# A change to a kernel

A Trainium2 kernel in raw Bass. Each change is traced through the code before it is run; then its result is given, and at the end why.

## The inputs

From the reference program:

~~~python
D_MODEL = 1024
BATCH = 1
SEQ = 1024
DEPTH = 1
D_MIX = D_MODEL
D_CONV = D_MIX // 2
CONV_GROUPS = 8
D_GLA = D_MIX - D_CONV
GLA_HEADS = 4
HEAD_V = D_GLA // GLA_HEADS
HEAD_K = HEAD_V // 2
D_GLA_K = GLA_HEADS * HEAD_K
GATE_RANK = 16
GATE_NORMALIZER = 16.0
CHUNK = 64
D_FF = 2816
CONV_WIDTH = 3
EPS = 1e-6
SPLIT_SIZES = (D_CONV, D_CONV, D_CONV,
               D_GLA_K, D_GLA_K, D_GLA, D_GLA,
               GATE_RANK, GATE_RANK)
D_IN = sum(SPLIT_SIZES)
N_MIXERS = 2
RMS_EPS = 1e-6
MLA_HEADS = 8
QK_NOPE_DIM = 128
QK_ROPE_DIM = 64
V_HEAD_DIM = 128
Q_LORA_RANK = 384
KV_LORA_RANK = 256
ROPE_THETA = 10000.0
Q_BLOCK = 128
MLA_WIDTH = MLA_HEADS * V_HEAD_DIM
MLA_QK_DIM = QK_NOPE_DIM + QK_ROPE_DIM
MLA_IN_WIDTH = Q_LORA_RANK + KV_LORA_RANK + QK_ROPE_DIM + MLA_WIDTH
HYENA_WIDTH = D_MODEL
HYENA_ORDER = 2
SHORT_CONV = 3
POS_EMB_DIM = 33
POS_BANDS = (POS_EMB_DIM - 1) // 2
FILTER_HIDDEN = 64
N_DIRS = 2
DECAY_TARGET = 1e-2
FAST_DECAY_PCT = 0.3
def setup_inputs(seed=0):
    out = dict(first_inputs(seed))
    for name, value in second_inputs(seed + 1).items():
        if name != "x":
            out[name + "_2"] = value
    return out
def setup_inputs(seed=0):
    import zlib
    import numpy as np
    out = dict(_drawn_inputs(seed))
    spreads = {}
    factors = {'gate_bias_fwd': 4.613,
     'gate_bias_bwd': 4.299,
     'l0_norm_2': 8.0,
     'l0_q_norm_2': 8.0,
     'l0_kv_norm_2': 8.0,
     'final_norm_2': 5.9}
    for name, (base, spread) in spreads.items():
        noise = np.random.default_rng([zlib.crc32(name.encode()), seed]).standard_normal(out[name].shape)
        drawn = base * np.exp(spread * noise) if base else spread * noise
        out[name] = jnp.asarray(drawn.astype(out[name].dtype))
    for name, factor in factors.items():
        out[name] = (out[name] * factor).astype(out[name].dtype)
    return out
~~~

## The kernel

This version passes the check below. Parts that the changes do not touch are left out, as marked.

~~~python
from contextlib import ExitStack
import concourse.bass as bass
from concourse import mybir
ACT = mybir.ActivationFunctionType
ALU = mybir.AluOpType
AX = mybir.AxisListType
F32 = mybir.dt.float32
F32R = mybir.dt.float32r
U8 = mybir.dt.uint8
P = 128
T = 1024
HT = 512
D = 1024
KT = D // P
# ... lines 15 to 17 left out
HEADS = 4
CH = 64
NCH = T // CH
DMA = 16
EPS = 1e-6
MH = 8
ROPE = 64
QR, KVR = 384, 256
# ... lines 26 to 31 left out
U_OUT = 25
U_FF = 33
U_LOOP = U_FF + 4
# ... lines 35 to 41 left out
C_HN = C_CN + CT
C_BIAS = C_HN + 1
# ... lines 44 to 47 left out
def block_kernel(nc, xT, w_units, cols, w_gate, cos_t, sin_t, ident_t, mask_t, outT):
    ctx = ExitStack()
    with ctx:
        def sem(name):
            return ctx.enter_context(nc.semaphore(name))
        def sb(name, shape, dt=F32):
            return ctx.enter_context(nc.sbuf_tensor(name, shape, dt))
# ... lines 55 to 60 left out
        gates = nc.dram_tensor("gates", (MH, P, T), F32, kind="Internal").ap()
        heads = nc.dram_tensor("heads", (MH, P, T), F32, kind="Internal").ap()
# ... lines 63 to 69 stand in the diff
        wl = sb("wl", [P, RING, 8, P], F32R)
        rstd = sb("rstd", [P, T])
        root = sb("root", [P, T])
        sq = sb("sq", [P, 2, T])
        stat = sb("stat", [P, 4, 4])
        xin, = over(("xin", [P, KT, T], F32))
        spill, sgo, gc, gb, conv, prod = over(
            ("spill", [P, 3, T], F32), ("sgo", [P, T], F32), ("gc", [P, T], F32), ("gb", [P, T], F32),
            ("conv", [P, T], F32), ("prod", [P, T + 2], F32))
        qd, kd, vt, _s, scf, scb, ty, qk1 = over(
            ("qd", [P, T], F32), ("kd", [P, T], F32), ("vt", [P, T], F32), ("pad1", [P, T], F32),
            ("scf", [P, HT], F32), ("scb", [P, HT], F32), ("ty", [P, T], F32), ("qk1", [P, 2, T], F32))
        yo, = over(("yo", [P, KT, T], F32))
# ... lines 83 to 87 left out
        ybh, ybl, qk0, ko, kot, vv, spv1 = over(
# ... lines 89 to 98 left out
        _y, _z, spv0, sc0, dec = over(
# ... lines 100 to 104 left out
        kph, kpl, cost, sint, cl, cq, acc = over(
            ("kph", [P, T], F32R), ("kpl", [P, T], F32R), ("cost", [P, T], F32), ("sint", [P, T], F32),
            ("cl", [P, CT, T], F32R), ("cq", [P, CT, T], F32), ("acc", [P, T], F32))
        _a, _b, knh, knl, rope, qhi = over(
            ("pad6", [P, 4, T], F32), ("pad7", [P, CT, T], F32), ("knh", [P, 2, T], F32R),
            ("knl", [P, 2, T], F32R), ("rope", [P, 2, HT], F32), ("qhi", [P, HT], F32R))
# ... lines 111 to 116 stand in the diff
            return psum[:, 2 * n:2 * n + 2, :].rearrange("p a b -> p (a b)")
        def head_parts(k):
# ... lines 119 to 128 left out
        unit_done = sem("unit_done")
        col_in, const_in, x_in = sem("col_in"), sem("const_in"), [sem(f"x_in{k}") for k in range(KT)]
        ones_set, m01_set, pad_set = sem("ones_set"), sem("m01_set"), sem("pad_set")
        mask_set = sem("mask_set")
        h_hi, h_lo, sq_ready, sq_used = sem("h_hi"), sem("h_lo"), sem("sq_ready"), sem("sq_used")
        root_ready, rstd_ready, evac = sem("root_ready"), sem("rstd_ready"), sem("evac")
        go_silu, spilled = sem("go_silu"), [sem(f"spilled{j}") for j in range(3)]
        gate_done, gate_fn, la_ready, cum_ready = sem("gate_done"), sem("gate_fn"), sem("la_ready"), sem("cum_ready")
        prod_ready, conv_mid, conv_sum = sem("prod_ready"), sem("conv_mid"), sem("conv_sum")
        ya_hi, ya_lo = sem("ya_hi"), sem("ya_lo")
        q_in, k_in, v_in, g_in = sem("q_in"), sem("k_in"), sem("v_in"), sem("g_in")
        exp_q, exp_k, to_last, exp_last = sem("exp_q"), sem("exp_k"), sem("to_last"), sem("exp_last")
        qi_ready, ki_ready, to_first = sem("qi_ready"), sem("ki_ready"), sem("to_first")
        kout_ready = sem("kout_ready")
        kt_done, vt_done, kot_ready, vv_ready = sem("kt_done"), sem("vt_done"), sem("kot_ready"), sem("vv_ready")
        kv_done, state_step, sc_done, sc_masked = sem("kv_done"), sem("state_step"), sem("sc_done"), sem("sc_masked")
        sc_ready, o_done, osq_ready, osum_done = sem("sc_ready"), sem("o_done"), sem("osq_ready"), sem("osum_done")
        oroot, o_norm, yb_hi, yb_lo = sem("oroot"), sem("o_norm"), sem("yb_hi"), sem("yb_lo")
        acc_step, half_sum, half_root, half_rstd = sem("acc_step"), sem("half_sum"), sem("half_root"), sem("half_rstd")
        half_tile, norm_sum = sem("half_tile"), sem("norm_sum")
        xr_in, res_scaled, res_ready, res_out = [sem("xr_in0"), sem("xr_in1")], sem("res_scaled"), sem("res_ready"), sem("res_out")
        yo_zero, up_evac, tap_sum = sem("yo_zero"), sem("up_evac"), sem("tap_sum")
# ... lines 151 to 153 left out
        csq_ready, cacc_step, csum_done, c_root, c_rstd = sem("csq_ready"), sem("cacc_step"), sem("csum_done"), sem("c_root"), sem("c_rstd")
# ... lines 155 to 170 left out
        PIECES = (
            ((1, 0, "N1", 6), (2, 0, "R1", 7), (2, 1, "V0", 7), (3, 0, "V1", 6), (3, 1, "K0", 7), (4, 0, "V2", 6),
# ... lines 173 to 178 stand in the diff
            for j, (at, where, kind, bk) in enumerate(PIECES[par]):
                if (at, where) == (step, place) and not (last and par and kind in AHEAD):
                    before = max((k + 1 for k in range(j) if PIECES[par][k][3] == bk), default=bk - 7)
                    found.append((base + j, kind, bk, base + before))
            return found
        def first_banks(number):
# ... lines 185 to 189 left out
        def _(sync):
# ... lines 191 to 218 left out
            for h in range(1, HEADS):
                sync.wait_ge(o_norm, 3 * h)
# ... lines 221 to 225 left out
            for k in range(KT):
                sync.wait_ge(fin_half, k + 1)
                sync.dma_start(outT[k, :, 0:HT], y3[:, k, 0:HT]).then_inc(out_half, DMA)
            sync.wait_ge(out_half, KT * DMA)
# ... lines 230 to 236 stand in the diff
            pool.memset(chunks[0:CH, :, 0:1], 0.0).then_inc(m01_set, 1)
            pool.wait_ge(m01_set, 2)
            pool.memset(chunks[CH:P, :, CH - 1:CH], 0.0).then_inc(m01_set, 1)
            pool.wait_ge(m01_set, 3)
            def split(u, s, slot_, loaded, used):
                pool.wait_ge(w_loaded[s], loaded)
                if used is not None:
                    pool.wait_ge(unit_done, used)
                pool.tensor_tensor(wh[:, slot_], wstage[:, s], ones[:, :].unsqueeze(1).to_broadcast([P, 8, P]),
                                   ALU.mult).then_inc(w_high, 1)
# ... lines 247 to 261 left out
            for h in range(1, HEADS):
                c3 = cum[:, h, :].rearrange("p (n c) -> p n c", c=CH)
                ko3 = ko[:, :].rearrange("p (n c) -> p n c", c=CH)
                pool.wait_ge(cum_ready, 2 * h + 2)
                pool.wait_ge(kt_done, h)
                pool.wait_ge(*((w_split, U_OUT + RING) if h == 1 else (ki_ready, h)))
                for rows, last, signal in ((slice(0, CH), CH - 1, to_first), (slice(CH, P), 0, to_last)):
                    pool.tensor_tensor(ko3[rows], c3[rows, :, last:last + 1].to_broadcast([CH, NCH, CH]),
                                       c3[rows], ALU.subtract).then_inc(signal, 1)
                    pool.wait_ge(to_first, h)
                pool.wait_ge(k_in, 2 * DMA * (h + 1))
                pool.wait_ge(exp_last, h + 1)
                pool.tensor_tensor(ko[:, :], kd[:, :], ko[:, :], ALU.mult).then_inc(kout_ready, 1)
# ... lines 275 to 281 stand in the diff
            for u in range(U_OUT + RING, (U_OUT // 6 + 1) * 6):
                split_one(u)
            def add_tiles(n):
                for k in range(1, KT):
                    pool.wait_ge(sq_ready, n * KT + k + 1)
                    pool.tensor_tensor(root[:, :], root[:, :], sq[:, k % 2, :], ALU.add).then_inc(sq_used, 1)
# ... lines 288 to 303 left out
        def _(pe):
# ... lines 305 to 325 left out
            def sums(out, x, start=True, stop=True):
                for half in range(2):
                    t = slice(half * HT, half * HT + HT)
                    mm = pe.matmul(out[:, t], ones[:, :], x[:, t], start=start, stop=stop)
                return mm
# ... lines 331 to 382 left out
            def gla_scores(h, s):
                qi, ki = ((qk0, qk1)[h % 2][:, n, :] for n in range(2))
# ... lines 385 to 387 left out
                for n in range(4):
                    tok = slice((4 * s + n) * P, (4 * s + n + 1) * P)
                    for way in range(2):
                        rows = slice(CH * way, CH * way + CH)
                        mm = pe.matmul(bank(2 + way)[:, n * P:(n + 1) * P], ki[rows, tok], qi[rows, tok],
                                       start=True, stop=True)
                mm.then_inc(sc_done, 1)
            def gla_output(h):
# ... lines 396 to 402 stand in the diff
                    pe.matmul(slot(0)[:, tok], vv[:, h % 2, tok], sc[:, tok], start=n % 4 == 0, stop=False,
                              skip_group_check=True)
                    for c in (2 * n, 2 * n + 1):
                        tok = slice(c * CH, (c + 1) * CH)
                        mm = pe.matmul(slot(0)[:, tok], spv[:, c, :], qi[:, tok], start=False,
                                       stop=c % 8 == 7, skip_group_check=True)
# ... lines 409 to 415 stand in the diff
                pe.wait_ge(evac, m + 27)
                for k in ks:
                    x, xk = Y[k]
                    if m < 2 and k >= 4:
                        pe.wait_ge(yb_lo, k - 3)
                    mm = products(slot((m + 1) % 3), (U_OUT + m) % RING, k, x, xk, k == 0, k == KT - 1)
                if ks[-1] == KT - 1:
                    mm.then_inc(unit_done, 1)
            for h in range(2):
                gla_turn(h)
# ... lines 426 to 436 left out
            pe.wait_ge(ya_lo, 4)
            pe.wait_ge(sc_masked, 2 * HEADS)
            out_unit(0, range(4))
            gla_norm(HEADS - 2)
# ... lines 441 to 447 stand in the diff
                out_unit(m)
            pe.wait_ge(w_split, U_FF)
            pe.wait_ge(evac, 27 + KT - 1)
            for half in range(2):
                t = slice(half * HT, half * HT + HT)
                for k, (x, xk) in enumerate(Y):
# ... lines 454 to 482 left out
            def ff_group(i, d, first):
                base = i * 12 + (U_LOOP + 6 * d)
# ... lines 485 to 599 left out
            def head_pair(pair, first, last):
                for par in range(2):
                    for n in range(8):
# ... lines 603 to 612 left out
                        elif not (first and par == 0):
# ... lines 614 to 620 stand in the diff
            with pe.Fori(1, 3) as pair:
# ... lines 622 to 671 left out
        def _(act):
            act.dma_start(col[:, :], cols).then_inc(col_in, DMA)
# ... lines 674 to 678 left out
            def high_and_square(src, gain, n, k):
                act.activation(hh[:, k, :], src, ACT.Copy, scale=col[:, gain + k:gain + k + 1]).then_inc(h_hi, 1)
# ... lines 681 to 698 stand in the diff
                    if j == 2:
# ... lines 700 to 702 left out
            with act.Fori(0, 4) as i:
                spills(i)
            act.wait_ge(rstd_ready, 1)
            for g in range(HEADS):
                z = sq[:, g % 2, :]
                act.wait_ge(evac, 14 + g)
                if g:
                    act.wait_ge(la_ready, g)
                act.activation(root[:, :], z, ACT.Abs).then_inc(gate_fn, 1)
                act.wait_ge(gate_fn, 3 * g + 1)
                act.activation(root[:, :], root[:, :], ACT.Exp, scale=-1.0).then_inc(gate_fn, 1)
                act.wait_ge(gate_fn, 3 * g + 2)
                act.activation(root[:, :], root[:, :], ACT.Ln, bias=1.0).then_inc(gate_fn, 1)
            for s in spilled:
                act.wait_ge(s, 4 * DMA)
            for way in range(2):
                rows = slice(CH * way, CH * way + CH)
                act.dma_start(kd[rows, :], mix[6 * P:6 * P + CH, :]).then_inc(k_in, DMA)
# ... lines 721 to 732 stand in the diff
                    act.wait_ge(state_step, 30 * (h - 1))
                last = cum[:, h, :].rearrange("p (n c) -> p n c", c=CH)
                act.activation(dec[0:CH, h % 2, :], last[0:CH, :, CH - 1], ACT.Exp, scale=1 / 16)
                act.activation(dec[CH:P, h % 2, :], last[CH:P, :, 0], ACT.Exp, scale=1 / 16)
                act.wait_ge(to_last, h + 1)
                act.activation(ko[:, :], ko[:, :], ACT.Exp, scale=1 / 16).then_inc(exp_last, 1)
            def decay_k(h):
                act.wait_ge(*((sc_done, 2 * (h - 1)) if h >= 2 else (unit_done, U_OUT)))
                act.activation((qk0, qk1)[h % 2][:, 1, :], cum[:, h, :], ACT.Exp, scale=-1 / 16).then_inc(exp_k, 1)
            def decay_q(h):
                act.wait_ge(*((o_done, h - 1) if h >= 2 else (unit_done, U_OUT)))
                act.activation((qk0, qk1)[h % 2][:, 0, :], cum[:, h, :], ACT.Exp, scale=1 / 16).then_inc(exp_q, 1)
            def turned_kv(h):
# ... lines 746 to 748 left out
                act.activation(kot[:, :], slot(2), ACT.Copy).then_inc(kot_ready, 1)
                act.wait_ge(vt_done, h + 1)
                act.activation(vv[:, h % 2, :], slot(3), ACT.Copy).then_inc(vv_ready, 1)
            def output_high(h):
                act.wait_ge(o_norm, 3 * h + 3)
                act.activation(ybh[:, h, :], tys[h % 2][:, :], ACT.Copy).then_inc(yb_hi, 1)
            for h in range(2):
# ... lines 756 to 761 stand in the diff
            for h in range(HEADS):
                if h + 2 < HEADS:
# ... lines 764 to 766 left out
                if h >= 2:
# ... lines 768 to 777 stand in the diff
            output_high(HEADS - 1)
            for k in range(2):
                act.dma_start(xr[:, k, :], xT[k]).then_inc(xr_in[k], DMA)
            def out_tile(m, b):
                act.wait_ge(unit_done, m + (U_OUT + 1))
                act.activation(yo[:, m, :], slot((b + 1) % 3), ACT.Copy)
                if not isinstance(m, int) or m >= 2:
                    act.wait_ge(acc_step, m - 1)
                act.activation(sq[:, b % 2, :], slot((b + 1) % 3), ACT.Square).then_inc(evac, 1)
            act.wait_ge(yb_lo, HEADS)
            for m in range(KT - 1):
                out_tile(m, m)
            for half in range(2):
                t = slice(half * HT, half * HT + HT)
                act.wait_ge(*((unit_done, U_FF) if half else (half_done, 1)))
                act.activation(yo[:, KT - 1, t], bank(4 + half), ACT.Copy)
                if half == 0:
                    act.wait_ge(acc_step, KT - 2)
                act.activation(sq[:, 1, t], bank(4 + half), ACT.Square).then_inc(evac if half else half_tile, 1)
                half_roots(half, 6 + half, half + 1)
            def residual(n, gain, source, dest):
                for k in range(KT):
                    act.wait_ge(res_ready, (n - 1) * KT + k + 1)
                    act.dma_start(dest[k], yo[:, k, :]).then_inc(res_out, DMA)
                    if k + 2 < KT:
# ... lines 803 to 810 stand in the diff
                act.wait_ge(a_mul, p + 1)
                act.activation(ah[:, b, :], cc[:, 1, :], ACT.Copy).then_inc(a_hi, 1)
            ff_pair(0, 0)
            ff_pair(1, 1)
            def ff_group(i, d, first):
                for j in range(2):
                    if not first:
                        act.wait_ge(unit_done, i * 12 + (U_LOOP + 6 * d - 6 + 0))
# ... lines 819 to 842 left out
            act.activation(kph[:, :], root[:, :], ACT.Copy).then_inc(kp_hi, 1)
            for n in range(CT):
                act.wait_ge(evac, 39 + n)
                if n >= 2:
                    act.wait_ge(cacc_step, n - 1)
                act.activation(sq[:, n % 2, :], cq[:, n, :], ACT.Square).then_inc(csq_ready, 1)
            def gate_tile(m, r):
                act.wait_ge(evac, m + 44)
# ... lines 851 to 865 stand in the diff
                    g = int(kind[1])
                    act.wait_ge(qp_sum, pair * 4 + (2 * par + g + (3 if kind in AHEAD else 1)))
                    act.activation(qhi[:, :], rope[:, 0, :], ACT.Copy).then_inc(qp_hi, 1)
                    return
                act.wait_ge(piece_done, number + 1)
# ... lines 871 to 878 left out
            def normalise(pair, par, n):
                c = pair * 16 + (8 * par + n)
                act.wait_ge(s_inv, c + 1)
                act.activation(pp[:, n % 4, :], pp[:, n % 4, :], ACT.Copy,
                               scale=stat[:, n % 4, 3:4]).then_inc(p_ready, 1)
# ... lines 884 to 912 left out
            def head_pair(pair, first, last):
                for par in range(2):
                    before = (pair, 0) if par else (pair - 1, 1)
                    for n in range(8):
# ... lines 917 to 942 left out
                        if last and par and n >= 3:
                            if n == 3:
                                act.wait_ge(piece_done, 4 * PAIR)
# ... lines 946 to 953 stand in the diff
            head_pair(0, True, False)
            with act.Fori(1, 3) as pair:
# ... lines 956 to 971 left out
            for m in range(KT - 1):
# ... lines 973 to 976 left out
                act.activation(y3[:, m, :], y3[:, m, :], ACT.Copy,
                               scale=col[:, C_FIN + m:C_FIN + m + 1]).then_inc(y_scaled, 1)
            for half in range(2):
# ... lines 980 to 983 left out
                act.activation(y3[:, KT - 1, t], y3[:, KT - 1, t], ACT.Copy,
                               scale=col[:, C_FIN + KT - 1:C_FIN + KT]).then_inc(y_scaled, 1)
# ... lines 986 to 991 left out
        def _(dve):
# ... lines 993 to 1022 left out
            dve.memset(prod[:, T + 1:T + 2], 0.0).then_inc(pad_set, 1)
            def spills(i):
                for j in range(3):
                    dve.wait_ge(unit_done, i * 3 + (j + 2))
                    if not isinstance(i, int):
                        dve.wait_ge(spilled[j], i * DMA)
                    scaled(spill[:, j, :], slot((1 + j) % 3), evac)
# ... lines 1030 to 1041 stand in the diff
                dve.tensor_tensor_scan(cum[0:CH, g, :], m01[0:CH, :], z[0:CH, :], 0.0, ALU.mult,
                                       ALU.add).then_inc(cum_ready, 1)
# ... lines 1044 to 1050 stand in the diff
                dve.wait_ge(unit_done, j * 3 + (U_CONV + 2))
                scaled(prod[:, 1:T + 1], slot(0), evac)
                dve.wait_ge(evac, j * 3 + 19)
                dve.tensor_tensor(prod[:, 1:T + 1], prod[:, 1:T + 1], gc[:, :], ALU.mult).then_inc(prod_ready, 1)
                dve.wait_ge(prod_ready, j + 1)
                dve.wait_ge(conv_mid, j + 1)
                dve.scalar_tensor_tensor(conv[:, :], prod[:, 0:T], tap(0), conv[:, :], ALU.mult,
                                         ALU.add).then_inc(conv_sum, 1)
                dve.wait_ge(conv_sum, j * 3 + 1)
# ... lines 1060 to 1096 stand in the diff
                if h or s:
                    dve.wait_ge(sc_ready, 2 * h + s)
                dve.copy_predicated(scf[:, :], mask[:, 0, :], bank(2))
                dve.copy_predicated(scb[:, :], mask[:, 1, :], bank(3)).then_inc(sc_masked, 1)
                dve.wait_ge(sc_masked, 2 * h + s + 1)
                dve.tensor_tensor(sc[:, s * HT:(s + 1) * HT], scf[:, :], scb[:, :], ALU.add).then_inc(sc_ready, 1)
            def states(h):
                spv = (spv0, spv1)[h % 2]
# ... lines 1105 to 1107 left out
                for n in range(NCH - 1):
                    for way, rows, c, to in ((0, slice(0, CH), n, n + 1),
                                             (1, slice(CH, P), NCH - 1 - n, NCH - 2 - n)):
                        if n:
                            dve.wait_ge(state_step, 30 * h + 2 * (n - 1) + way + 1)
                        dve.scalar_tensor_tensor(spv[rows, to, :], spv[rows, c, :],
                                                 dec[rows, h % 2, c:c + 1], chunk_kv(c)[rows, :], ALU.mult,
                                                 ALU.add).then_inc(state_step, 1)
# ... lines 1116 to 1130 stand in the diff
            first_keys()
            head_scores(0)
            head_scores(1)
            for h in range(HEADS):
# ... lines 1135 to 1140 stand in the diff
                else:
                    dve.wait_ge(signal, count)
                    dve.tensor_tensor(out, out, src, ALU.add).then_inc(signal, 1)
            for m in range(KT - 1):
                dve.wait_ge(evac, 30 + m)
                add_squares(root[:, :], sq[:, m % 2, :], m, acc_step, m)
# ... lines 1147 to 1152 left out
            def residual(n, post, gain):
                for k in range(KT + 1):
                    if k < KT:
# ... lines 1156 to 1160 left out
                        dve.tensor_tensor(yo[:, k, :], yo[:, k, :], xr[:, k % 2, :],
                                          ALU.add).then_inc(res_ready, 1)
                    if k:
                        low_of(yo[:, k - 1, :], gain, n, k - 1)
            dve.wait_ge(half_rstd, 2)
            residual(1, C_POST, C_FPRE)
            inverse(2)
# ... lines 1168 to 1181 stand in the diff
                        between(0)
                    for n in (0, 2):
                        dve.wait_ge(tap_sum, p * 6 + (3 * s + n // 2 + 1))
                        dve.scalar_tensor_tensor(cc[:, s, :], uu[:, s, n:n + T], tap(s, n), cc[:, s, :], ALU.mult,
                                                 ALU.add).then_inc(tap_sum, 1)
                between(1)
                dve.wait_ge(tap_sum, p * 6 + 6)
                dve.wait_ge(act_silu, p + 1)
                dve.tensor_tensor(cc[:, 1, :], cc[:, 1, :], cc[:, 0, :], ALU.mult).then_inc(a_mul, 1)
                between(2)
# ... lines 1192 to 1199 stand in the diff
                else:
                    dve.wait_ge(unit_done, base + 2)
                dve.tensor_tensor(yo[:, m, :], yo[:, m, :], slot(2 + m % 2), ALU.add).then_inc(down_evac, 1)
            def ff_group(i, d):
                base = i * 12 + (U_LOOP + 6 * d)
# ... lines 1205 to 1262 left out
            def gate_tile(m):
                dve.wait_ge(unit_done, U_L0 + 7 + m)
                if m >= 3:
                    dve.wait_ge(gate_out[m % 3], DMA * (m // 3))
                scaled(gspill[:, m % 3, :], slot(L0_SLOTS[6 + m]), evac)
# ... lines 1268 to 1270 left out
            for n in range(2):
                dve.wait_ge(c_root, n + 1)
                inv = (acc, root)[n][:, :]
# ... lines 1274 to 1287 left out
            def piece(number, kind, bk, out_before, pair, par):
                half = int(kind[1])
                if kind[0] == "R":
# ... lines 1291 to 1297 left out
                    dve.scalar_tensor_tensor(qps[:, half, :], f32(qhi[:, :]), col[:, C_LOW:C_LOW + 1],
                                             rope[:, 0, :], ALU.mult, ALU.add).then_inc(qp_lo, 1)
                    return
                if kind[0] == "K":
                    part = slice(half * HT, half * HT + HT)
                    out, high = knl[:, 1 - par, part], knh[:, 1 - par, part]
                elif kind[0] == "N":
                    out, high = qnl[:, half, :], qnh[:, half, :]
                else:
                    out, high = (x[:, 2 * half:2 * half + 2, :].rearrange("p a b -> p (a b)") for x in (vl, vh))
# ... lines 1308 to 1314 stand in the diff
            def maxima(pair, par, n):
                c = pair * 16 + (8 * par + n)
# ... lines 1317 to 1319 left out
                dve.tensor_scalar(stat[:, n % 4, 1:2], stat[:, n % 4, 0:1], -SOFT, None,
                                  ALU.mult).then_inc(s_bias, 1)
# ... lines 1322 to 1335 left out
            def head_pair(pair, first, last):
                for par in range(2):
                    before = (pair, 0) if par else (pair - 1, 1)
                    for n in range(8):
# ... lines 1340 to 1352 left out
                        inverse_sum(pair, par, n)
                        if last and par and n >= 3:
# ... lines 1355 to 1361 stand in the diff
                head_pair(pair, False, False)
            head_pair(3, False, True)
# ... lines 1364 to 1454 left out
def _tables(np):
    inv = (1.0 / (np.float32(10000.0) ** (np.arange(0, ROPE, 2, dtype=np.float32) / np.float32(ROPE)))).astype(np.float32)
# ... lines 1457 to 1485 left out
~~~

## The check

Each version is built for the chip and then run in the instruction-level simulator with its race detector on. The run must end, and the outputs must be finite and agree with the reference within bounds. A version can fail by a data race, a semaphore race, a deadlock, NaN or inf, wrong values, a read of memory that it has not written, or a refusal by the build. The simulator fills memory that was never written with NaN and refuses most reads of bytes that still belong to an earlier tile. The race detector takes semaphore waits and drains, with what follows from them, as order. Queue order serves between TensorE's matmuls and transposes, except in the row-tile case below; on another engine it does not order a compute instruction's write after an earlier compute instruction's read, whatever the distance. It also counts as data races, when nothing orders them, two engines on one PSUM bank and 32-partition quadrant, reads included; two matmuls from different row tiles of one tiling mode into one bank and quadrant; and two Pool instructions in which different Q7 cores both read or both write the same 16 partitions, the cores being counted from each operand's start partition. A wait on an engine's compute instruction covers its earlier compute instructions. Most reads of SBUF or PSUM bytes last written under another tensor's name are refused, padding included.

## Change 1, to the kernel above

~~~diff
--- before.py
+++ after.py
@@ -63,7 +63,7 @@
         col = sb("col", [P, NC])
         idn = sb("idn", [P, P])
         ones = sb("ones", [P, P])
-        epsc = sb("epsc", [P, 1])
+        epsc = sb("epsc", [P, 2])
         mask = sb("mask", [P, 2, HT], U8)
         wstage = sb("wstage", [P, STG, 8, P])
         wh = sb("wh", [P, RING, 8, P], F32R)
@@ -111,6 +111,7 @@
         sb("region3", [P, 15 * T + 8])
         psum = ctx.enter_context(nc.psum_tensor("psum", [P, 8, HT], F32))
         tys = (ty, rstd)
+        roots = (root, root, root, kot)
         def bank(n):
             return psum[:, n, :]
         def slot(n):
@@ -173,6 +174,7 @@
              (4, 1, "K1", 7), (5, 0, "V3", 6), (5, 1, "N0", 7), (6, 0, "R0", 7)),
             ((1, 0, "N1", 6), (2, 0, "R1", 7), (3, 0, "K0", 6), (4, 0, "K1", 7), (5, 0, "N0", 6), (6, 0, "R0", 7)))
         AHEAD = ("K0", "K1", "N0", "R0")
+        FIRST = ("K0", "R0", "K1", "N0")
         PAIR = len(PIECES[0]) + len(PIECES[1])
         def pieces(pair, par, step, place, last):
             base, found = pair * PAIR + (len(AHEAD) + len(PIECES[0]) * par), []
@@ -230,7 +232,8 @@
         @block.gpsimd
         def _(pool):
             pool.memset(ones[:, :], 1.0)
-            pool.memset(epsc[:, :], EPS).then_inc(ones_set, 1)
+            pool.memset(epsc[:, 1:2], EPS * CH)
+            pool.memset(epsc[:, 0:1], EPS).then_inc(ones_set, 1)
             pool.memset(m01[:, :], 1.0).then_inc(m01_set, 1)
             pool.wait_ge(m01_set, 1)
             chunks = m01[:, :].rearrange("p (n c) -> p n c", c=CH)
@@ -275,7 +278,10 @@
                 ki = (qk0, qk1)[h % 2][:, 1, :]
                 pool.wait_ge(exp_k, h + 1)
                 pool.tensor_tensor(ki, kd[:, :], ki, ALU.mult).then_inc(ki_ready, 1)
-            for h in range(HEADS):
+            pool.wait_ge(q_in, 2 * DMA * HEADS)
+            pool.wait_ge(exp_q, HEADS)
+            pool.tensor_tensor(qk1[:, 0, :], qd[:, :], qk1[:, 0, :], ALU.mult).then_inc(qi_ready, 1)
+            for h in range(HEADS - 1):
                 pool.wait_ge(yb_hi, h + 1)
                 pool.tensor_tensor(ybl[:, h, :], tys[h % 2][:, :], ybh[:, h, :].bitcast(F32),
                                    ALU.subtract).then_inc(yb_lo, 1)
@@ -396,7 +402,9 @@
                 qi, sc, spv = (qk0, qk1)[h % 2][:, 0, :], (sc0, sq[:, 1, :])[h % 2], (spv0, spv1)[h % 2]
                 pe.wait_ge(sc_ready, 2 * h + 2)
                 pe.wait_ge(state_step, 30 * (h + 1))
-                if h:
+                if h == HEADS - 1:
+                    pe.wait_ge(osq_ready, h)
+                elif h:
                     pe.wait_ge(oroot, h)
                 for n in range(TT):
                     tok = slice(n * P, (n + 1) * P)
@@ -409,7 +417,9 @@
                 mm.then_inc(o_done, 1)
             def gla_norm(h):
                 pe.wait_ge(osq_ready, h + 1)
-                sums(slot(0), sq[:, 0, :]).then_inc(osum_done, 1)
+                if h == HEADS - 2:
+                    pe.wait_ge(state_step, 30 * HEADS)
+                sums(slot(3 if h == HEADS - 2 else 0), sq[:, 0, :]).then_inc(osum_done, 1)
             Y = [((yah, yal), k) for k in range(4)] + [((ybh, ybl), k) for k in range(4)]
             def out_unit(m, ks=range(KT)):
                 pe.wait_ge(w_split, m + (U_OUT + 1))
@@ -441,7 +451,7 @@
             gla_output(HEADS - 1)
             out_unit(1, range(4))
             gla_norm(HEADS - 1)
-            for ks in (range(4, KT - 1), [KT - 1]):
+            for ks in ([4, 5], [6], [7]):
                 for m in range(2):
                     out_unit(m, ks)
             for m in range(2, KT - 1):
@@ -614,7 +624,7 @@
                             turn(*before, n + 6)
                         for todo_piece in pieces(pair, par, n, 1, last):
                             piece(*todo_piece, pair, par)
-            for number, kind in enumerate(AHEAD):
+            for number, kind in enumerate(FIRST):
                 piece(number, kind, *first_banks(number), -1, 1)
             pe.wait_ge(evac, 51)
             head_pair(0, True, False)
@@ -681,18 +691,18 @@
                 if k >= 3:
                     act.wait_ge(sq_used, n * (KT - 1) + k - 2)
                 act.activation(sq[:, k % 2, :] if k else root[:, :], src, ACT.Square).then_inc(sq_ready, 1)
-            def take_root(out, src, count, done, signal):
-                act.activation(out, src, ACT.Sqrt, bias=epsc[:, :], scale=1.0 / count).then_inc(signal, 1)
+            def take_root(out, src, count, eps, signal):
+                act.activation(out, src, ACT.Sqrt, bias=epsc[:, eps:eps + 1], scale=1.0 / count).then_inc(signal, 1)
             def half_roots(half, n, count):
                 act.wait_ge(half_sum, count)
-                take_root(root[:, half * HT:half * HT + HT], bank(n), D, None, half_root)
+                take_root(root[:, half * HT:half * HT + HT], bank(n), D, 0, half_root)
             act.wait_ge(col_in, DMA)
             for k in range(KT):
                 act.wait_ge(x_in[k], DMA)
                 high_and_square(xin[:, k, :], C_PRE, 0, k)
             act.wait_ge(norm_sum, 1)
             act.wait_ge(ones_set, 1)
-            take_root(root[:, :], slot(3), D, None, root_ready)
+            take_root(root[:, :], slot(3), D, 0, root_ready)
             def spills(i):
                 for j in range(3):
                     act.wait_ge(evac, i * 3 + (j + 2))
@@ -721,12 +731,17 @@
                 act.dma_start(qd[rows, :], mix[0:CH, :]).then_inc(q_in, DMA)
             act.dma_start(vt[:, :], mix[P:2 * P, :]).then_inc(v_in, DMA)
             act.dma_start(sgo[:, :], mix[2 * P:3 * P, :]).then_inc(g_in, DMA)
-            with act.Fori(0, 4) as j:
+            def centre_tap(j):
                 act.wait_ge(prod_ready, j + 1)
                 act.activation(conv[:, :], prod[:, 1:T + 1], ACT.Copy,
                                scale=col[:, bass.ds(j * 3 + (C_CA + 1), 1)]).then_inc(conv_mid, 1)
+            def conv_high(j):
                 act.wait_ge(conv_sum, j * 3 + 3)
                 act.activation(yah[:, j, :], conv[:, :], ACT.Copy).then_inc(ya_hi, 1)
+            with act.Fori(0, 3) as j:
+                centre_tap(j)
+                conv_high(j)
+            centre_tap(3)
             def decay_last(h):
                 act.wait_ge(cum_ready, 2 * h + 2)
                 if h >= 2:
@@ -756,6 +771,8 @@
                 decay_last(h)
                 decay_k(h)
                 decay_q(h)
+                if h == 0:
+                    conv_high(3)
                 turned_kv(h)
             decay_last(2)
             decay_k(2)
@@ -768,10 +785,12 @@
                     act.wait_ge(yb_lo, h - 1)
                 act.activation(tys[h % 2][:, :], slot(0), ACT.Copy)
                 act.activation(sq[:, 0, :], slot(0), ACT.Square).then_inc(osq_ready, 1)
+                act.wait_ge(osum_done, h + 1)
+                if 0 < h < HEADS - 1:
+                    act.wait_ge(o_norm, 3 * h - 1)
+                take_root(roots[h][:, :], slot(3 if h == HEADS - 2 else 0), P, 1, oroot)
                 if h:
                     output_high(h - 1)
-                act.wait_ge(osum_done, h + 1)
-                take_root(root[:, :], slot(0), P, None, oroot)
                 if h + 3 < HEADS:
                     decay_last(h + 3)
                     decay_k(h + 3)
@@ -803,8 +822,14 @@
                         act.dma_start(xr[:, k % 2, :], source[k + 2]).then_inc(xr_in[k % 2], DMA)
                     high_and_square(yo[:, k, :], gain, n, k)
                 act.wait_ge(norm_sum, n + 1)
-                take_root(root[:, :], slot(3), D, None, root_ready)
+                take_root(root[:, :], slot(3), D, 0, root_ready)
             residual(1, C_FPRE, xT, resid1)
+            act.wait_ge(h_lo, 2 * KT)
+            act.wait_ge(res_out, KT * DMA)
+            for k in range(KT):
+                act.activation(yo[:, k, :].rearrange("p (a b) -> p a b", b=P),
+                               ones[:, :].unsqueeze(1).to_broadcast([P, KT, P]), ACT.Copy,
+                               scale=0.0).then_inc(yo_zero, 1)
             def ff_pair(p, b):
                 act.wait_ge(tap_sum, p * 6 + 3)
                 act.activation(cc[:, 0, :], cc[:, 0, :], ACT.Silu).then_inc(act_silu, 1)
@@ -851,15 +876,19 @@
                 act.activation(gspill[:, r, :], gspill[:, r, :], ACT.Silu).then_inc(gate_silu, 1)
                 act.wait_ge(gate_silu, m + 1)
                 act.dma_start(gates[m], gspill[:, r, :]).then_inc(gate_out[r], DMA)
+            gate_tile(0, 0)
+            gate_tile(1, 1)
             for n in range(2):
                 act.wait_ge(csum_done, n + 1)
-                take_root((acc, root)[n][:, :], slot(3), (QR, KVR)[n], None, c_root)
+                take_root((acc, root)[n][:, :], slot(3), (QR, KVR)[n], 0, c_root)
                 for k in (range(QT), range(QT, CT))[n]:
                     act.wait_ge(c_norm, k + 1)
                     if k == 0:
                         act.wait_ge(res_out, 2 * KT * DMA)
                     act.activation(ch[:, k, :], cq[:, k, :], ACT.Copy).then_inc(c_hi, 1)
-            for m in range(KT):
+                if n == 0:
+                    gate_tile(2, 2)
+            for m in range(3, KT):
                 gate_tile(m, m % 3)
             def piece(number, kind, bk, out_before, pair, par):
                 if kind[0] == "R":
@@ -946,8 +975,8 @@
                             if n >= 4:
                                 load_head(n - 2)
                             head_high(n - 3)
-            for number, kind in enumerate(AHEAD):
-                if kind == "N0":
+            for number, kind in enumerate(FIRST):
+                if kind == "R0":
                     for j, gate_stored in enumerate(gate_out):
                         act.wait_ge(gate_stored, (3, 3, 2)[j] * DMA)
                 piece(number, kind, *first_banks(number), -1, 1)
@@ -1030,12 +1059,19 @@
             spills(0)
             with dve.Fori(1, 4) as i:
                 spills(i)
+            def biased(g):
+                dve.wait_ge(gate_done, g + 1)
+                if g >= 2:
+                    dve.wait_ge(cum_ready, 2 * g - 2)
+                dve.tensor_scalar(sq[:, g % 2, :], slot((13 + g) % 3), col[:, C_BIAS + g:C_BIAS + g + 1], None,
+                                  ALU.add).then_inc(evac, 1)
             dve.wait_ge(m01_set, 3)
             for g in range(HEADS):
                 z = sq[:, g % 2, :]
-                dve.wait_ge(gate_done, g + 1)
-                dve.tensor_scalar(z, slot((13 + g) % 3), col[:, C_BIAS + g:C_BIAS + g + 1], None,
-                                  ALU.add).then_inc(evac, 1)
+                if g == 0:
+                    biased(0)
+                if g + 1 < HEADS:
+                    biased(g + 1)
                 dve.wait_ge(gate_fn, 3 * g + 3)
                 dve.scalar_tensor_tensor(z, z, 0.0, root[:, :], ALU.min, ALU.subtract).then_inc(la_ready, 1)
                 dve.wait_ge(la_ready, g + 1)
@@ -1044,7 +1080,7 @@
                 dve.tensor_tensor_scan(cum[CH:P, g, ::-1], m01[CH:P, ::-1], z[CH:P, ::-1], 0.0, ALU.mult,
                                        ALU.add).then_inc(cum_ready, 1)
             dve.wait_ge(pad_set, 1)
-            with dve.Fori(0, 4) as j:
+            def convolved(j):
                 tap = lambda n: col[:, bass.ds(j * 3 + (C_CA + n), 1)]
                 dve.wait_ge(unit_done, j * 3 + (U_CONV + 1))
                 scaled(gc[:, :], slot(2), evac)
@@ -1060,37 +1096,48 @@
                 dve.scalar_tensor_tensor(conv[:, :], prod[:, 2:T + 2], tap(2), conv[:, :], ALU.mult,
                                          ALU.add).then_inc(conv_sum, 1)
                 dve.wait_ge(unit_done, j * 3 + (U_CONV + 3))
+            def gated_conv(j):
                 scaled(gb[:, :], slot(1), evac)
                 dve.wait_ge(evac, j * 3 + 20)
                 dve.wait_ge(conv_sum, j * 3 + 2)
                 dve.tensor_tensor(conv[:, :], conv[:, :], gb[:, :], ALU.mult).then_inc(conv_sum, 1)
+            def conv_low(j):
                 dve.wait_ge(ya_hi, j + 1)
                 dve.tensor_tensor(yal[:, j, :], conv[:, :], f32(yah[:, j, :]), ALU.subtract).then_inc(ya_lo, 1)
-            dve.memset(scf[:, :], 0.0)
-            dve.memset(scb[:, :], 0.0)
-            dve.wait_ge(unit_done, U_OUT)
-            for spv in (spv0, spv1):
-                dve.memset(spv[0:CH, 0, :], 0.0)
-                ins = dve.memset(spv[CH:P, NCH - 1, :], 0.0)
-            ins.then_inc(pad_set, 1)
-            dve.wait_ge(pad_set, 2)
+            with dve.Fori(0, 3) as j:
+                convolved(j)
+                gated_conv(j)
+                conv_low(j)
+            convolved(3)
             def queries(h):
                 qi = (qk0, qk1)[h % 2][:, 0, :]
                 dve.wait_ge(q_in, 2 * DMA * (h + 1))
                 dve.wait_ge(exp_q, h + 1)
-                dve.scalar_tensor_tensor(qi, qd[:, :], CH ** -0.5, qi, ALU.mult, ALU.mult).then_inc(qi_ready, 1)
+                dve.tensor_tensor(qi, qd[:, :], qi, ALU.mult).then_inc(qi_ready, 1)
             def first_keys():
                 c3 = cum[:, 0, :].rearrange("p (n c) -> p n c", c=CH)
                 ko3 = ko[:, :].rearrange("p (n c) -> p n c", c=CH)
+                dve.wait_ge(unit_done, U_OUT)
                 for rows, last in ((slice(0, CH), CH - 1), (slice(CH, P), 0)):
                     ins = dve.tensor_tensor(ko3[rows], c3[rows, :, last:last + 1].to_broadcast([CH, NCH, CH]),
                                             c3[rows], ALU.subtract)
                 ins.then_inc(to_last, 1)
+                gated_conv(3)
                 dve.wait_ge(k_in, 2 * DMA)
                 dve.wait_ge(exp_last, 1)
                 dve.tensor_tensor(ko[:, :], kd[:, :], ko[:, :], ALU.mult).then_inc(kout_ready, 1)
                 dve.wait_ge(exp_k, 1)
                 dve.tensor_tensor(qk0[:, 1, :], kd[:, :], qk0[:, 1, :], ALU.mult).then_inc(ki_ready, 1)
+                queries(0)
+                conv_low(3)
+                dve.wait_ge(ya_lo, 4)
+                dve.memset(scf[:, :], 0.0)
+                dve.memset(scb[:, :], 0.0)
+                for spv in (spv0, spv1):
+                    dve.memset(spv[0:CH, 0, :], 0.0)
+                    ins = dve.memset(spv[CH:P, NCH - 1, :], 0.0)
+                ins.then_inc(pad_set, 1)
+                dve.wait_ge(pad_set, 2)
             def masked(h, s):
                 sc = (sc0, sq[:, 1, :])[h % 2]
                 dve.wait_ge(sc_done, 2 * h + s + 1)
@@ -1116,15 +1163,17 @@
             def head_norm(h):
                 out = tys[h % 2][:, :]
                 dve.wait_ge(oroot, h + 1)
-                dve.reciprocal(root[:, :], root[:, :]).then_inc(o_norm, 1)
+                inv = roots[h][:, :]
+                dve.reciprocal(inv, inv).then_inc(o_norm, 1)
                 dve.wait_ge(o_norm, 3 * h + 1)
-                dve.tensor_tensor(out, out, root[:, :], ALU.mult).then_inc(o_norm, 1)
+                dve.tensor_tensor(out, out, inv, ALU.mult).then_inc(o_norm, 1)
                 dve.wait_ge(o_norm, 3 * h + 2)
                 dve.wait_ge(g_in, DMA * (h + 1))
                 dve.scalar_tensor_tensor(out, out, col[:, C_HN:C_HN + 1], sgo[:, :], ALU.mult,
                                          ALU.mult).then_inc(o_norm, 1)
             def head_scores(h):
-                queries(h)
+                if 0 < h < HEADS - 1:
+                    queries(h)
                 masked(h, 0)
                 states(h)
                 masked(h, 1)
@@ -1135,6 +1184,9 @@
                 if h + 2 < HEADS:
                     head_scores(h + 2)
                 head_norm(h)
+            dve.wait_ge(yb_hi, HEADS)
+            dve.tensor_tensor(ybl[:, HEADS - 1, :], tys[(HEADS - 1) % 2][:, :], f32(ybh[:, HEADS - 1, :]),
+                              ALU.subtract).then_inc(yb_lo, 1)
             def add_squares(out, src, m, signal, count):
                 if m == 0:
                     dve.tensor_copy(out, src).then_inc(signal, 1)
@@ -1168,14 +1220,14 @@
             dve.memset(uu[:, :, 0:1], 0.0)
             dve.memset(uu[:, :, T + 1:T + 2], 0.0).then_inc(pad_set, 1)
             dve.wait_ge(pad_set, 3)
-            dve.wait_ge(res_out, KT * DMA)
-            dve.memset(yo[:, :, :], 0.0).then_inc(yo_zero, 1)
-            dve.wait_ge(yo_zero, 1)
-            def ff_pair(p, b, base, between, first=0):
+            def ff_pair(p, b, base, between, first=0, together=False):
                 tap = lambda s, n: col[:, bass.ds(p * 6 + (C_CF + 3 * s + n), 1)]
-                for s in range(2):
+                def projected(s):
                     dve.wait_ge(unit_done, base + (s + 1))
                     scaled(uu[:, s, 1:T + 1], slot(first + s), up_evac)
+                for s in range(2):
+                    for now in ((0, 1) if s == 0 else ()) if together else (s,):
+                        projected(now)
                     dve.wait_ge(up_evac, p * 2 + (s + 1))
                     dve.tensor_scalar(cc[:, s, :], uu[:, s, 1:T + 1], tap(s, 1), None, ALU.mult).then_inc(tap_sum, 1)
                     if s:
@@ -1192,8 +1244,9 @@
                 dve.wait_ge(a_hi, p + 1)
                 dve.tensor_tensor(al[:, b, :], cc[:, 1, :], f32(ah[:, b, :]), ALU.subtract).then_inc(a_lo, 1)
             nothing = lambda m: None
-            ff_pair(0, 0, U_FF, nothing)
+            ff_pair(0, 0, U_FF, nothing, 0, True)
             ff_pair(1, 1, U_FF + 2, nothing, 2)
+            dve.wait_ge(yo_zero, KT)
             def down(base, groups, m):
                 if m < KT - 1:
                     dve.wait_ge(down_done, groups * 7 + (m + 1))
@@ -1308,7 +1361,7 @@
                 low(out, bank(bk), high, plain(number, pair, par, kind), piece_hi, piece_out)
             def plain(number, pair, par, kind):
                 if isinstance(pair, int) and pair < 0:
-                    return number + 1
+                    return {"K0": 1, "K1": 2, "N0": 3}[kind]
                 order = [p[2] for p in PIECES[par]]
                 here = sum(k[0] != "R" for k in order[:order.index(kind) + 1])
                 return pair * 12 + (3 + 8 * par + here)
@@ -1355,7 +1408,7 @@
                             head_low(n - 3)
             def head_low(k):
                 low(head_parts(k)[1], sq[:, k % 2, :], head_parts(k)[0], k + 1, oh_ready, ol_ready)
-            for number, kind in enumerate(AHEAD):
+            for number, kind in enumerate(FIRST):
                 piece(number, kind, *first_banks(number), -1, 1)
             head_pair(0, True, False)
             with dve.Fori(1, 3) as pair:
~~~

### Trace

1. The hunks in order.
- `epsc` grows to two columns. `roots = (root, root, root, kot)` is new.
- `FIRST` reorders the four first pieces; Pool memsets both `epsc` columns.
- Pool takes the head 3 query (`qi_ready`), and only three of the `yb_lo` steps.
- PE: `gla_output(3)` waits `osq_ready`; `gla_norm(2)` sums into slot 3; `out_unit` parts become [4,5], [6], [7].
- ACT: `take_root` gets an eps index. The conv loop is split into `centre_tap` and `conv_high`, with `conv_high(3)` moved behind `decay_q(0)`. `take_root` comes before `output_high`. `yo` is zeroed on ACT, and gate tiles 0 to 2 move earlier.
- DVE: `biased(g+1)` is hoisted. The conv is split, with `gated_conv(3)` and `conv_low(3)` inside `first_keys`, and the memsets follow them. Queries lose `CH ** -0.5`. `head_norm` uses `roots[h]`. DVE takes the fourth `yb_lo`. `ff_pair` gains `together`, `yo_zero` counts to KT, and `plain` gives the first pieces' numbers by kind.

2. Scale. Without 1/8 on q, the head output is 8 times larger and its mean square 64 times. `EPS * CH` is 64 EPS, so the root is 8 times larger and the quotient is unchanged. Bias `epsc[:, eps:eps + 1]` is [P,1], and the increment on the second memset covers the first. This closes.

3. `biased`. For g=2 it overwrites sq[:,0] after `cum_ready >= 2`, meaning both scans of g=0. For g=3 it waits for 4. ACT's Abs read of the old tile is covered by the earlier `gate_fn` wait (3 for g=0). The `evac` order stays 14, 15, 16, 17, which closes it.

4. Conv, middle trip j=1: `convolved`, `gated_conv`, `conv_low` run as before, and `conv_sum` goes 4, 5, 6. For j=3 DVE runs `convolved(3)` (`conv_sum` 10, 11), then `first_keys`. U_CONV + 12 is U_OUT if the conv units end there; `unit_done` for the third unit is already waited for in `convolved`, so the extra U_OUT wait cannot close a cycle. ACT's `decay_last(0)` needs `to_last` 1, issued before `gated_conv(3)`. `conv_high(3)` needs `conv_sum` 12, which `gated_conv(3)` supplies without ACT. There is no deadlock.

5. Which bytes does `conv` share? The first group is spill 0..3T, sgo 3T..4T, gc 4T..5T, gb 5T..6T, conv 6T..7T, prod from 7T. The second is qd 0, kd T, vt 2T, pad1 3T, scf and scb 4T..5T, ty 5T..6T, qk1 6T..8T. `pad1` stands where `sgo` stays live, so both groups start at one base. `qk1[:, 0, :]` is `conv`; `qk1[:, 1, :]` lies on `prod`.

6. Who writes `qk1[:, 0, :]` first? ACT's `decay_q(1)`: `act.activation((qk0, qk1)[h % 2][:, 0, :], ... ).then_inc(exp_q, 1)`. Its wait for h=1 is `(unit_done, U_OUT)`. The last reads of `conv` are ACT's `conv_high(3)` and DVE's `conv_low(3)`. DVE's order is now `to_last` 1, `gated_conv(3)`, `kout_ready` 1, `ki_ready` 1, `queries(0)`, then `conv_low(3)`.

7. Does some wait order `decay_q(1)` behind `conv_low(3)`? ACT's sequence is `decay_last(0)`, `decay_k(0)`, `decay_q(0)`, `conv_high(3)`, `turned_kv(0)`, `decay_last(1)`, `decay_k(1)`, `decay_q(1)`.
- `conv_sum` 12 comes from `gated_conv(3)`, before `conv_low(3)`.
- `turned_kv(0)` shows `vt_done` 1; three of its lines are left out. The turn of keys needs `kout_ready` 1, which DVE issues before `conv_low(3)`.
- `decay_last(1)` needs `cum_ready` 4 and `to_last` 2. Pool gives `to_last` 2 after `kt_done` 1 and `w_split`, neither tied to `ya_lo`.
- PE's `ya_lo` wait stands after both turns and feeds none of these.
So nothing shown orders the ACT write after the DVE read. Before the change, `conv_low(3)` stood ahead of `to_last` 1 in DVE's queue, and that wait covered it.

8. ACT against itself: `conv_high(3)` reads `conv`, and `decay_q(1)` writes those bytes. Queue order does not order a write after a read on ACT, and ACT waits on nothing shown that follows `ya_hi` 4. The same bytes race twice. `decay_k(1)` over `prod` is safe: `conv_sum` 12 follows the tap reads, and ACT's own `centre_tap(3)` read lies behind `conv_mid`.

9. `yb_lo` is incremented three times by Pool and once by DVE. DVE's waits for `yb_hi` 4; Pool's third waits for `yb_hi` 3. ACT waits only for `yb_lo` 2 before the head 3 copy, and `output_high(3)` waits only for `o_norm` 12. PE's `pe.wait_ge(yb_lo, k - 3)` at k=6 needs 3, which Pool 1, Pool 2 and DVE's step can also meet. That is a semaphore race, later in the run. `qi_ready` also has two sources, but Pool waits for `q_in` of head 3; the guard on that qd load is in left-out lines.

10. Roots: at h=1 ACT waits for `o_norm` 2 and at h=2 for 5, the multiply that last read `root`. Head 3 writes `kot`, whose PE readers precede `osum_done` 4. Slot 3 for `gla_norm(2)` waits for `state_step` 120, after all reads of the states' products. `gla_output(3)` overwrites slot 0 after `osq_ready` 3, covering ACT's reads. These close.

11. The `yo` zeroing follows `norm_sum`, `h_lo` 16 and `res_out` 128, so every reader is done; `ones` is finite, so times 0.0 gives 0. DVE waits for `yo_zero` 8 before the adds. `together` yields `up_evac` 1 and 2 before either tap. `plain` gives K0 1, K1 2, N0 3, matching `FIRST` without R0. Gate tile order on DVE and gspill's place are in left-out lines.

12. Ranking: the unordered `conv` / `qk1[:, 0, :]` pair comes in the GLA prologue on every schedule, since the detector goes by waits. The `yb_lo` ambiguity comes several phases later. A data race is expected first; an unseen wait in `turned_kv(0)` could remove it, and then the semaphore race would remain.

Verdict before the run: it fails with a data race (chance of passing: 7 in 100).

### Result

The version failed with a data race.

~~~text
RaceCondition: Single-core race (core 0)
WRITE(qk1) without proper synchronization with prior op READ(conv) which is DVE instruction #88, but this WRITE is only synchronized with DVE instructions through #85.
Prior Instruction I-8140 : DVE TensorTensor wait:S[ya_hi]>=4 out=[dt.float32r@yal_set+3072:[[4096, 128], [1, 1024]]] in=[dt.float32@conv_set:[[1024, 128], [1, 1024]], dt.float32@yah_set+3072:[[4096, 128], [1, 1024]]] op=AluOpType.subtract  update:S[ya_lo]++1
Current Instruction I-6841 : ACT Activation wait:S[unit_done]>=25 out=[dt.float32@qk1_set:[[2048, 128], [1, 1024]]] in=[dt.float32@cum_set+1024:[[4096, 128], [1, 1024]], 0, 0.0625, 0] func=ActivationFunctionType.Exp  update:S[exp_q]++1
~~~

## Trying a fix

Steps 6 to 8 found it: prior I-8140 is `conv_low(3)`, DVE #88; current I-6841 is `decay_q(1)`, waiting only `unit_done` 25, with DVE covered through #85. It must wait for `ya_lo` 4. Step 9's uncounted fourth `yb_lo` likewise needs ordering behind Pool's three.

~~~diff
--- before.py
+++ after.py
@@ -757,4 +757,6 @@
             def decay_q(h):
                 act.wait_ge(*((o_done, h - 1) if h >= 2 else (unit_done, U_OUT)))
+                if h == 1:
+                    act.wait_ge(ya_lo, 4)
                 act.activation((qk0, qk1)[h % 2][:, 0, :], cum[:, h, :], ACT.Exp, scale=1 / 16).then_inc(exp_q, 1)
             def turned_kv(h):
@@ -1186,4 +1188,5 @@
                 head_norm(h)
             dve.wait_ge(yb_hi, HEADS)
+            dve.wait_ge(yb_lo, HEADS - 1)
             dve.tensor_tensor(ybl[:, HEADS - 1, :], tys[(HEADS - 1) % 2][:, :], f32(ybh[:, HEADS - 1, :]),
                               ALU.subtract).then_inc(yb_lo, 1)
~~~

`ya_lo` 4 follows DVE's read and, through `ya_hi` 4, ACT's own read of `conv`. DVE reaches it with `exp_q` 1 and `conv_high(3)`, both ahead in ACT's queue, so no cycle arises. `yb_lo` 3 then precedes DVE's increment, and Pool needs only `yb_hi` 3 for it. The remaining risk is a later fault that the first hid, most likely in the two-source `qi_ready` count or the reordered gate tiles, whose guards are partly left out. Chance of passing: 75 in 100.

The patched version passed the check.

The pass confirms both added waits together, with no deadlock; it was not run on a chip. `act.wait_ge(ya_lo, 4)` cures the reported pair and gives up `decay_q(1)` overlapping `conv_low(3)`; `decay_k(1)` stays ahead of it. `dve.wait_ge(yb_lo, HEADS - 1)` was not tested alone. "Pool needs only `yb_hi` 3" is too narrow: its steps also stand behind `pool.wait_ge(exp_q, HEADS)` and the `q_in` wait.

## Why change 1 failed

By the check's statement, semaphore waits and drains, with what follows from them, give order, and a wait on a compute instruction covers it, the compute instructions earlier in its queue and what they had themselves waited for, but nothing later in that queue. Before the change, the whole conv loop preceded `first_keys()`, so ACT's wait for `to_last` reached every read of `conv`. Change 1 put `conv_low(3)` behind `to_last` 1 and `kout_ready` 1, and no wait of ACT before `decay_q(1)` reached it there. The Trainium skill's architecture page calls unsynchronised concurrent access to the same memory a real hazard, so a chip could write exponentials over `conv` before `yal` is computed.

The trace in hindsight. Step 7 decided it, on the aliasing from step 5. Its path through `turned_kv(0)` rested partly on three left-out lines; the message's #85 supports it. Step 4 assumed where the conv units end, and I-6841's wait for 25 confirms only U_OUT. Step 8's ACT read-then-write pair was not reported on its own; the `ya_lo` wait covers it as well. Step 9's `yb_lo` race never showed in a run, as the data race came first and the patched version orders DVE's step behind Pool's three. The pass supports steps 2, 3, 10 and 11 in the simulator.

To carry over. When an instruction that reads a buffer is moved later in its queue, list the aliases of that buffer and check that each later writer's waits reach the moved read, because a wait on an earlier instruction of that queue no longer covers it.
